# A change to a kernel

A Trainium2 kernel in Tile for eight cores. Each change is traced through the code before it is run; then its result is given, and at the end why.

## The inputs

From the reference program:

~~~python
D_MODEL = 1024
BATCH = 1
SEQ = 1024
DEPTH = 1
DEC_BATCH = 1
DEC_SEQ = 256
PAST_LEN = 128
D_PLE = 256
D_CONV = D_MODEL // 2
D_RWKV = D_MODEL // 2
HEAD_SIZE = 64
N_HEADS = D_RWKV // HEAD_SIZE
LORA_W = 64
LORA_A = 64
LORA_G = 128
D_FF = 11 * D_MODEL // 4
NORM_EPS = 1e-6
GN_EPS = HEAD_SIZE * 1e-5
IN_SIZES = (D_CONV, D_CONV, D_CONV, D_RWKV, D_RWKV, D_RWKV,
            LORA_W + LORA_A, LORA_W + LORA_A, LORA_G, D_MODEL, D_MODEL)
IN_COLS = sum(IN_SIZES)
kernel_name = 'hybrid_bidir_conv_rwkv7_encoder'
_drawn_inputs = setup_float32
def setup_float32(seed: int = 0) -> dict:
    key = jax.random.key(0)
    ks = iter(jax.random.split(key, 48))
    L = DEPTH
    def nrm(shape, scale):
        return scale * jax.random.normal(next(ks), shape, jnp.float32)
    def gain(shape):
        return 1.0 + nrm(shape, 0.05)
    return {
        'x_prompt': nrm((BATCH, SEQ, D_MODEL), 1.0),
        'x_sample': nrm((DEC_BATCH, DEC_SEQ, D_MODEL), 1.0),
        'p_prompt': nrm((DEPTH, BATCH, SEQ, D_PLE), 1.0),
        'p_sample': nrm((DEPTH, DEC_BATCH, DEC_SEQ, D_PLE), 1.0),
        'norm_mix_pre': gain((L, D_MODEL)),
        'norm_mix_post': gain((L, D_MODEL)),
        'norm_ffn_pre': gain((L, D_MODEL)),
        'norm_ffn_post': gain((L, D_MODEL)),
        'norm_ple_post': gain((L, D_MODEL)),
        'w_in': nrm((L, D_MODEL, IN_COLS), D_MODEL ** -0.5),
        'conv_w': nrm((L, 3, D_CONV), 3 ** -0.5),
        'conv_b': nrm((L, D_CONV), 0.02),
        'w_branch_a': nrm((L, D_CONV, D_MODEL), D_CONV ** -0.5),
        'shift_mu': jax.random.uniform(next(ks), (L, 2, LORA_W + LORA_A), jnp.float32, 0.2, 0.8),
        'decay_w0': -3.0 + nrm((L, 2, D_RWKV), 1.5),
        'decay_w2': nrm((L, 2, LORA_W, D_RWKV), 0.1),
        'iclr_a0': nrm((L, 2, D_RWKV), 0.5),
        'iclr_a2': nrm((L, 2, LORA_A, D_RWKV), LORA_A ** -0.5),
        'gate_g2': nrm((L, LORA_G, D_RWKV), LORA_G ** -0.5),
        'k_k': 0.85 + nrm((L, D_RWKV), 0.05),
        'k_a': 1.0 + nrm((L, D_RWKV), 0.05),
        'r_k': nrm((L, N_HEADS, HEAD_SIZE), 0.1),
        'gn_w': gain((L, D_RWKV)),
        'gn_b': nrm((L, D_RWKV), 0.02),
        'w_branch_b': nrm((L, D_RWKV, D_MODEL), D_RWKV ** -0.5),
        'w_out': nrm((L, D_MODEL, D_MODEL), D_MODEL ** -0.5),
        'w_up': nrm((L, D_MODEL, 2 * D_FF), D_MODEL ** -0.5),
        'ffn_conv_w': nrm((L, 3, 2 * D_FF), 3 ** -0.5),
        'ffn_conv_b': nrm((L, 2 * D_FF), 0.02),
        'w_down': nrm((L, D_FF, D_MODEL), D_FF ** -0.5),
        'w_ple': nrm((L, D_PLE, D_MODEL), D_PLE ** -0.5),
        'w_ple_gate': nrm((L, D_MODEL, D_MODEL), D_MODEL ** -0.5),
    }
def setup_float32(seed=0):
    import zlib
    import numpy as np
    out = dict(_drawn_inputs(seed))
    spreads = {}
    factors = {'conv_b': 4.466,
     'decay_w2': 3.699,
     'k_k': 3.633,
     'k_a': 3.395,
     'gn_w': 3.322,
     'gn_b': 8.0,
     'ffn_conv_b': 3.845}
    for name, (base, spread) in spreads.items():
        noise = np.random.default_rng([zlib.crc32(name.encode()), seed]).standard_normal(out[name].shape)
        drawn = base * np.exp(spread * noise) if base else spread * noise
        out[name] = __import__('jax').numpy.asarray(drawn.astype(out[name].dtype))
    for name, factor in factors.items():
        out[name] = (out[name] * factor).astype(out[name].dtype)
    return out
def setup_inputs():
    return {k: jnp.asarray(v).astype(jnp.bfloat16) for k, v in setup_float32(0).items()}
~~~

## The kernel

This version passes the check below. Parts that the changes do not touch are left out, as marked.

~~~python
# ... lines 1 to 3 stand in the diff
import concourse.bass as bass
from concourse import mybir
BF = mybir.dt.bfloat16
F32 = mybir.dt.float32
I32 = mybir.dt.int32
ACT = mybir.ActivationFunctionType
ALU = mybir.AluOpType
AX = mybir.AxisListType
P = 128
KO = 8
CDEC = math.exp(-0.5)
UW = 1288
NL = 166
LH = 168
NF = 164
# ... lines 19 to 34 left out
def _const_table():
# ... lines 36 to 38 left out
    parts = []
# ... lines 40 to 77 left out
def kernel(tc, ins, outs):
    nc = tc.nc
    V, S, G, T, SY = nc.vector, nc.scalar, nc.gpsimd, nc.tensor, nc.sync
    ctab, ccol = _const_table()
    cdram = nc.inline_tensor(ctab, name="ctab")
    mdram = nc.inline_tensor(_mask_table(), name="mtab")
    CW = ctab.shape[1]
    pid_s = nc.sync.partition_id()
    RG = [list(range(8))]
    def tt(eng, out, a, b, op):
        return eng.tensor_tensor(out, a, b, op)
    def rsqrt_newton(pool, out, x, shape, tag, iters=2):
        y = pool.tile(shape, F32, name=f"nwy_{tag}", tag=f"nwy{shape[-1]}", bufs=2)
        t = pool.tile(shape, F32, name=f"nwt_{tag}", tag=f"nwt{shape[-1]}", bufs=2)
        V.tensor_scalar(y[:].bitcast(I32), x.bitcast(I32), 1, None, ALU.logical_shift_right)
        V.tensor_scalar(y[:].bitcast(I32), y[:].bitcast(I32), -1.0, float(0x5F3759DF), ALU.mult, ALU.add)
        for it in range(iters):
            V.scalar_tensor_tensor(t[:], x, -0.5, y[:], ALU.mult, ALU.mult)
            tt(V, t[:], t[:], y[:], ALU.mult)
            dst = out if it == iters - 1 else y[:]
            V.scalar_tensor_tensor(dst, t[:], 1.5, y[:], ALU.add, ALU.mult)
    with (
# ... lines 100 to 105 stand in the diff
            return psp.tile(shape, dt, name="psw", tag="w", bufs=5)
        def psd(shape, dt=F32):
            return psp.tile(shape, dt, name="psd", tag="d", bufs=3)
        def psx(shape, dt=F32):
            cyc[0] += 1
            return psw(shape, dt) if cyc[0] % 8 < 5 else psd(shape, dt)
        ct = pp.tile([P, CW], BF, name="ct")
# ... lines 113 to 115 left out
        ident = cc("ident")
        u_own = pp.tile([P, KO, LH], BF, name="u_own")
        yb = pp.tile([P, 4, NL], BF, name="yb", tag="yb")
        tg = pp.tile([P, 16, NL], BF, name="tg")
        ma = pp.tile([P, KO, NL], BF, name="ma")
        xe = pp.tile([P, KO, LH], BF, name="xe")
        xo = xe[:, :, 1:167]
# ... lines 123 to 165 stand in the diff
                nc.sync.dma_start(out=xs[:, i, :], in_=src)
                if i == 1:
                    for q in range(3):
                        nc.sync.dma_start(
                            out=wA[:, :, 64 * q:64 * q + 64],
                            in_=w_in[:, bass.ds(pid_s * 64 + (1536 + 512 * q), 64)].rearrange("(ko ki) n -> ki ko n", ki=P),
                        )
            for nm, r0, n in (("norm_mix_post", 8, 8), ("norm_ffn_pre", 16, 8),
                              ("norm_ffn_post", 24, 8), ("norm_ple_post", 32, 8), ("conv_b", 52, 4)):
                nc.gpsimd.dma_start(out=v1[r0:r0 + n, :], in_=ins[nm][0].rearrange("(r c) -> r c", c=P))
            nc.gpsimd.dma_start(out=v1[40:52, :], in_=ins["conv_w"][0].rearrange("t (r c) -> (t r) c", c=P))
            hb = kp.tile([P, 5, 64], BF, name="hb")
# ... lines 178 to 194 stand in the diff
            T.transpose(pv[:, 0:58], v1[0:58, :], ident[0:58, 0:58])
            V.tensor_copy(vec[:], pv[:, 0:58])
            V.tensor_scalar(xb, xb, mk[:, 0:1], None, ALU.mult)
            xgs = kp.tile([P, 2, KO, LH], BF, name="xgs", tag="X1")
            xg, sqo = xgs[:, 0], xgs[:, 1]
            gpre = vec[:, 0:8].unsqueeze(2)
            pt = psd([P, KO, P], BF)
# ... lines 202 to 208 left out
            S.copy(xe[:, :, 130:168], pt2[:, :, 2:40])
            for h in range(2):
                hs_ = slice(4 * h, 4 * h + 4)
                tt(V, sqo[:, hs_, :], xe[:, hs_, :], xe[:, hs_, :], ALU.mult)
            tt(V, xg, xe[:], gpre.to_broadcast([P, KO, LH]), ALU.mult)
# ... lines 214 to 257 stand in the diff
                        T.transpose(pt[:, ko, :], xs[:, i, ko * P:(ko + 1) * P], ident)
                    V.tensor_copy(uT[:, :, 128 * i:128 * i + P], pt[:])
                ps = psw([P, 2, 192])
                for h in range(2):
                    c0 = 128 * (2 * i2 + h)
# ... lines 263 to 271 stand in the diff
            r_ = rkv[:, :, 0, :]
            k_ = rkv[:, :, 1, :]
            v_ = rkv[:, :, 2, :]
            def zl(i, d):
# ... lines 276 to 283 stand in the diff
                    for d in range(2):
                        T.matmul(ps[:, h, d, :], zl(2 * i2 + h, d), wl2[:, d, :], start=True, stop=False)
                        T.matmul(ps[:, h, d, :], cc("ones"), brow[:, d, :, :].rearrange("p a b -> p (a b)"), start=False, stop=True)
                S.activation(th[:, 2 * i2:2 * i2 + 2].rearrange("p i d a n -> p (i d a n)"), ps[:].rearrange("p a b c -> p (a b c)"), ACT.Tanh, scale=0.5)
                V.tensor_scalar(sig[:, 2 * i2:2 * i2 + 2].rearrange("p i d a n -> p (i d a n)"),
                                th[:, 2 * i2:2 * i2 + 2].rearrange("p i d a n -> p (i d a n)"), 0.5, 0.5, ALU.mult, ALU.add)
            pv2 = psd([P, 4, 64], BF)
# ... lines 291 to 296 stand in the diff
                for i in range(a, b):
                    T.matmul(ps[:, i - a, :], zl(i, 2), g2[:], start=True, stop=True)
                S.copy(gt[:, a:b, :], ps[:, 0:b - a, :])
            def hbc(q):
# ... lines 301 to 313 stand in the diff
            V.tensor_reduce(s10[:], sq[:], AX.X, ALU.add)
            V.tensor_scalar(s10[:], s10[:], 1e-24, None, ALU.max)
            rsqrt_newton(kp, rk10[:], s10[:], [P, 10], "kk", iters=3)
# ... lines 317 to 332 stand in the diff
                tt(V, kd[:, :, d, :], kka[:], asig[:, :, d, :], ALU.mult)
                tt(V, kd[:, :, d, :], kd[:, :, d, :], k1[:], ALU.add)
            eR = kp.tile([P, 4, 10, 2, 64], BF, name="eR", tag="Z")
            for i0, n in ((0, 4), (4, 4), (8, 2)):
                for q, (nm, sc) in enumerate((("tri_i", -CDEC), ("tri_x", -CDEC), ("tri_s", -CDEC))):
# ... lines 338 to 348 left out
                if d == 0:
                    return c
                return 7 - c if c < 8 else 17 - c
            for d in range(2):
# ... lines 353 to 359 stand in the diff
            for d in range(2):
                tt(V, PQKR[:, 0, :, d, :], nb[:, :, d, :], eR[:, 3, :, d, :], ALU.mult)
                tt(V, PQKR[:, 1, :, d, :], kd[:, :, d, :], eR[:, 3, :, d, :], ALU.mult)
                tt(V, PQKR[:, 2, :, d, :], kkr[:], eR[:, 1, :, d, :], ALU.mult)
                tt(V, PQKR[:, 3, :, d, :], r_, eR[:, 0, :, d, :], ALU.mult)
# ... lines 365 to 371 stand in the diff
                ps = psd([P, 3, LH])
                for q in range(3):
                    for ko in range(KO):
                        T.matmul(ps[:, q, :], wc[q][:, ko, 128 * j:128 * j + 128], u_own[:, ko, :], start=ko == 0, stop=ko == KO - 1)
                hs = kp.tile([P, LH], F32, name="hs", tag="hs", bufs=2)
# ... lines 377 to 402 left out
            fills = [lambda j=j: f_conv(j) for j in range(4)] + [lambda o=o: f_gate(o) for o in range(0, 16, 3)] + [lambda o=o: f_ba(o) for o in range(0, 8, 3)]
            def fill():
                if fills:
                    fills.pop(0)()
            TT = kp.tile([P, 10, 4, P], BF, name="TT", tag="W10")
            for c2 in range(5):
                pt = psw([P, 2, 4, P], BF)
# ... lines 410 to 417 left out
            GM = kp.tile([P, 2, 10, 4, P], BF, name="GM", tag="B20")
            for c in range(10):
                for d in range(2):
                    sl = slice(64 * d, 64 * d + 64)
                    ps = psw([P, 4, P])
                    rhs = TT[sl, c, 2:4, :].rearrange("p q t -> p (q t)")
# ... lines 424 to 430 stand in the diff
                        tt(G, gmo, gmo, cc("mask" + str(d)), ALU.mult)
                if c in (2, 5, 8):
                    fill()
            AA = kp.tile([P, 4, 2, 10, P], BF, name="AA", tag="U20")
            Ab = [AA[:, q] for q in range(2)]
            ATb = [AA[:, 2 + q] for q in range(2)]
            cgs = ((0, 4), (4, 4), (8, 2))
            for d in range(2):
                sl = slice(64 * d, 64 * d + 64)
                for c0, n in cgs:
                    ps = psw([P, 4, P])
                    for c in range(c0, c0 + n):
                        T.matmul(ps[:, c - c0, :], TT[sl, c, 2, :], TT[sl, c, 0, :], start=True, stop=True)
                    tt(V, Ab[0][:, d, c0:c0 + n, :], ps[:, 0:n, :], cc("maskA" + str(d)).unsqueeze(1).to_broadcast([P, n, P]), ALU.mult)
            for d in range(2):
                for a, b in ((0, 8), (8, 10)):
                    ps = psw([P, 8, 64])
# ... lines 448 to 453 stand in the diff
                ATo = ATb[j % 2]
                def AT(d, c):
                    return GM[:, d, c, 0, :] if j == 0 else ATb[(j + 1) % 2][:, d, c, :]
                for d in range(2):
                    for c0, n in cgs:
# ... lines 459 to 467 left out
                        if j < 5:
                            pa = psw([P, 4, P])
                            for c in range(c0, c0 + n):
                                T.matmul(pa[:, c - c0, :], AT(d, c), Ai[:, d, c, :], start=True, stop=True)
                            if (d * 3 + c0 // 4) % 2 == 0:
                                S.copy(Ao[:, d, c0:c0 + n, :], pa[:, 0:n, :])
# ... lines 474 to 487 stand in the diff
                ps = psw([P, 8, 64])
                pn = psw([P, 8, 64])
                for d in range(2):
                    pd = slice(64 * d, 64 * d + 64)
                    for c in range(a, b):
                        j = step_of(c, d) - a
                        T.matmul(ps[pd, j, :], XF[:, d, c, 0:64], Q2[:, c, d, :], start=True, stop=True)
                        T.matmul(pn[pd, j, :], K2[:, c, d, :], v_[:, c, :], start=True, stop=False)
                        T.matmul(pn[pd, j, :], Q2[:, c, d, :], XF[:, d, c, 64:128], start=False, stop=True)
                    tt(V, Mbd[pd, a:b, 64 * d:64 * d + 64], ps[pd, 0:b - a, :], dg[pd, a:b, :], ALU.add)
                m = b - a - 1
                tt(V, Nw[:, a:b - 1, :], pn[:, 0:m, :], wmd[:, a + 1:b, 0:1].to_broadcast([P, m, 64]), ALU.mult)
# ... lines 500 to 505 stand in the diff
                        V.tensor_copy(Sst[:, j + 1, :], Nw[:, j, :])
                    else:
                        ps = psw([P, 64])
                        T.matmul(ps[:], Mbd[:, j, :], Sst[:, j, :], start=True, stop=True)
                        V.scalar_tensor_tensor(Sst[:, j + 1, :], ps[:], wmd[:, j + 1, 0:1], Nw[:, j, :], ALU.mult, ALU.add)
# ... lines 511 to 590 stand in the diff
                for o in range(o0, o0 + no):
                    for h in range(4):
                        T.matmul(ps[:, o - o0, :], wbv[:, h, 128 * o:128 * o + 128], recv2[:, h, :], start=h == 0, stop=h == 3)
                V.scalar_tensor_tensor(mg[:, o0:o0 + no, :], tg[:, 8 + o0:8 + o0 + no, :], 1.0, ps[:, 0:no, :], ALU.add, ALU.mult)
                tt(V, mg[:, o0:o0 + no, :], mg[:, o0:o0 + no, :], ma[:, o0:o0 + no, :], ALU.add)
            def colsum_rstd(sqt, n, name):
# ... lines 597 to 606 stand in the diff
                mgt = fp.tile([P, KO, n], F32, name="mgt_" + name, tag="mgt", bufs=1)
                for o0 in range(0, 8, 3):
                    no = min(3, 8 - o0)
                    ps = psx([P, 3, n])
                    for o in range(o0, o0 + no):
# ... lines 612 to 616 left out
                rr = colsum_rstd(sqt, n, name)
                for h in range(2):
                    hs_ = slice(4 * h, 4 * h + 4)
# ... lines 620 to 622 left out
            proj_norm_res(lambda k, o: wo[o // 4][:, k, 128 * (o % 4):128 * (o % 4) + 128], lambda k: mg[:, k, :], KO, NL, 0.5, 8, xo, x1, "mix")
            sq2 = fp.tile([P, KO, NL], BF, name="sq2", tag="sqt", bufs=2)
            for h in range(2):
                S.activation(sq2[:, 4 * h:4 * h + 4, :], x1[:, 4 * h:4 * h + 4, :], ACT.Square)
            rr2 = colsum_rstd(sq2, NL, "ffn")
# ... lines 628 to 638 stand in the diff
                for g in range(2):
                    for ko in range(KO):
                        T.matmul(ps[:, g, :], wu[j // 2][:, g, ko, 128 * (j % 2):128 * (j % 2) + 128], u2[:, ko, :], start=ko == 0, stop=ko == KO - 1)
                hh = []
                for g in range(2):
                    cj = 22 * g + j
                    t = fp.tile([P, NF], F32, name=f"h{g}", tag=f"h{g}", bufs=3)
                    S.activation(t[:], ps[:, g, 1:165], ACT.Identity, bias=fcv[:, 3, cj:cj + 1], scale=fcv[:, 1, cj:cj + 1])
                    V.scalar_tensor_tensor(t[:], ps[:, g, 0:164], fcv[:, 0, cj:cj + 1], t[:], ALU.mult, ALU.add)
                    V.scalar_tensor_tensor(t[:], ps[:, g, 2:166], fcv[:, 2, cj:cj + 1], t[:], ALU.mult, ALU.add)
                    hh.append(t)
# ... lines 650 to 659 stand in the diff
            pw = fp.tile([P, KO, NF], BF, name="pw")
            for o0 in range(0, 8, 3):
                no = min(3, 8 - o0)
                ps = psx([P, 3, NF])
                for o in range(o0, o0 + no):
# ... lines 665 to 668 left out
            sq3 = fp.tile([P, KO, NF], BF, name="sq3", tag="sqt", bufs=2)
            for o0 in range(0, 8, 3):
                no = min(3, 8 - o0)
                ps = psx([P, 3, NF])
                for o in range(o0, o0 + no):
                    for k in range(KO):
                        T.matmul(ps[:, o - o0, :], wpg[o // 4][:, k, 128 * (o % 4):128 * (o % 4) + 128], x2b[:, k, :], start=k == 0, stop=k == KO - 1)
# ... lines 676 to 681 stand in the diff
                V.scalar_tensor_tensor(tq[:, ko, :], tq[:, ko, :], vec[:, 32 + ko:33 + ko], rr3[:], ALU.mult, ALU.mult)
            for h in range(2):
                tt(V, x3[:, 4 * h:4 * h + 4, :], tq[:, 4 * h:4 * h + 4, :], x2[:, 4 * h:4 * h + 4, :], ALU.add)
            fin = fp.tile([P, 1024], BF, name="fin")
            fins = fp.tile([32, 1024], BF, name="fins")
            pt = psx([P, KO, P], BF)
            pt2 = psx([32, KO, P], BF)
            for ko in range(KO):
                T.transpose(pt[:, ko, :], x3[:, ko, 0:128], ident)
                T.transpose(pt2[:, ko, :], x3[:, ko, 132:164], ident)
            S.copy(fin[:], pt[:].rearrange("p a b -> p (a b)"))
            V.tensor_copy(fins[:], pt2[:].rearrange("p a b -> p (a b)"))
            ev = fp.tile([P, 8, 1024], BF, name="ev")
            evs = fp.tile([32, 8, 1024], BF, name="evs")
            with tc.collective(replica_groups=RG, shared_outs=[ev[:], evs[:]], sems=2) as cx:
                s1, s2 = cx.sems
                i1 = cx.remote_dma_broadcast_einops(ev[:], fin[:], remote_sem=s1, repeat="R p f -> S p R f")
                i2 = cx.remote_dma_broadcast_einops(evs[:], fins[:], remote_sem=s2, repeat="R p f -> S p R f")
                cx.wait_inc(s1, i1, acquire=[ev[:]])
                cx.wait_inc(s2, i2, acquire=[evs[:]])
            nc.sync.dma_start(out=outs[0][0].rearrange("(r p) f -> p r f", p=P), in_=ev[:])
            nc.scalar.dma_start(out=outs[1][0].rearrange("(r p) f -> p r f", p=32), in_=evs[:])
~~~

## The check

Each version is built for the chip and then run in the instruction-level simulator with its race detector on. The run must end, and the outputs must be finite and agree with the reference within bounds. A version can fail by a data race, a semaphore race, a deadlock, NaN or inf, wrong values, a read of memory that it has not written, or a refusal by the build. The simulator fills memory that was never written with NaN and refuses most reads of bytes that still belong to an earlier tile. Tile gives a tile its slot at its first write; tiles of one tag take their slots in the order in which the code first writes them, while other ready work may be reordered; a deadlock over slots is found when the kernel is built. The race detector takes semaphore waits and drains, with what follows from them, as order. Queue order serves between TensorE's matmuls and transposes, except in the row-tile case below; on another engine it does not order a compute instruction's write after an earlier compute instruction's read, whatever the distance. It also counts as data races, when nothing orders them, two engines on one PSUM bank and 32-partition quadrant, reads included; two matmuls from different row tiles of one tiling mode into one bank and quadrant; and two Pool instructions in which different Q7 cores both read or both write the same 16 partitions, the cores being counted from each operand's start partition. A wait on an engine's compute instruction covers its earlier compute instructions. Most reads of SBUF or PSUM bytes last written under another tensor's name are refused, padding included.

## Change 1, to the kernel above

~~~diff
--- before.py
+++ after.py
@@ -1,3 +1,4 @@
+import contextlib
 import math
 import ml_dtypes
 import numpy as np
@@ -100,6 +101,7 @@
         tc.sbuf_pool(name="pers", bufs=1) as pp,
         tc.sbuf_pool(name="wts", bufs=1) as wp,
         tc.psum_pool(name="ps", bufs=1) as psp,
+        contextlib.ExitStack() as ctx,
     ):
         cyc = [0]
         def psw(shape, dt=F32):
@@ -123,43 +125,49 @@
         pT = pp.tile([P, 2, NF], BF, name="pT")
         vec = pp.tile([P, 58], F32, name="vec")
         fcv = pp.tile([P, 4, 44], F32, name="fcv")
-        obp = pp.tile([P, 1284], BF, name="obp")
         send = pp.tile([P, 8, NL], BF, name="send")
         recv = pp.tile([P, 8, NL], BF, name="recv")
         bcon = pp.tile([P, 4], F32, name="bcon")
         V.memset(bcon[:, 0:1], 1e-6)
-        G.memset(obp[:], 0.0)
         G.memset(send[:], 0.0)
         WB = 5
         wq = []
-        def wblk(src3, parts=P, pool=None, tag="wblk", bufs=WB):
+        def wblk(src3, parts=P, pool=None, tag="wblk", bufs=WB, after=None):
             t = (pool or wp).tile([P, 4096], BF, name="wblk", tag=tag, bufs=bufs)
             a, b = src3.shape[1], src3.shape[2]
+            if after is not None:
+                G.tensor_copy(t[0:1, 0:1], after)
             v = t[0:parts, 0:a * b].rearrange("p (a b) -> p a b", a=a)
             nc.sync.dma_start(out=v, in_=src3)
             return v
         w_in = ins["w_in"][0]
         def win_cols(c0, n):
             return w_in[:, c0:c0 + n].rearrange("(ko ki) n -> ki ko n", ki=P)
-        with tc.sbuf_pool(name="wkv", bufs=1) as kp:
+        kp_cm = tc.sbuf_pool(name="wkv", bufs=1, side="left")
+        kp = kp_cm.__enter__()
+        ka_cm = tc.sbuf_pool(name="wkva", bufs=1, side="right")
+        ka = ka_cm.__enter__()
+        if True:
             uT = kp.tile([P, KO, 1280], BF, name="uT", tag="U20")
             xab = kp.tile([P, 2, 1024], BF, name="xab", tag="X0")
             xa, xb = xab[:, 0, :], xab[0:40, 1, :]
-            mk = kp.tile([40, 1], BF, name="mk")
+            mk = ka.tile([40, 1], BF, name="mk")
             xpd, xsd = ins["x_prompt"][0], ins["x_sample"][0]
             nc.sync.dma_start(out=xa, in_=xpd[bass.ds(pid_s * 128, 128), :])
-            nc.scalar.dma_start(out=ct[:], in_=cdram[:, :])
+            nc.scalar.dma_start(out=ct[:, 0:P], in_=cdram[:, 0:P])
             nc.sync.dma_start(out=xb[0:2, :], in_=xpd[bass.ds((pid_s * 128 + 1022) % 1024, 2), :])
             nc.sync.dma_start(out=xb[2:4, :], in_=xpd[bass.ds((pid_s * 128 + 128) % 1024, 2), :])
             nc.sync.dma_start(out=xb[4:6, :], in_=xsd[bass.ds((pid_s * 32 + 254) % 256, 2), :])
             nc.sync.dma_start(out=xb[6:38, :], in_=xsd[bass.ds(pid_s * 32, 32), :])
             nc.sync.dma_start(out=xb[38:40, :], in_=xsd[bass.ds((pid_s * 32 + 32) % 256, 2), :])
             nc.sync.dma_start(out=mk[:], in_=mdram[bass.ds(pid_s * 40, 40), :])
-            v1 = kp.tile([64, P], BF, name="v1")
+            v1 = ka.tile([64, P], BF, name="v1")
             nc.scalar.dma_start(out=v1[0:8, :], in_=ins["norm_mix_pre"][0].rearrange("(r c) -> r c", c=P))
             nc.scalar.dma_start(out=v1[56:58, :], in_=ins["shift_mu"][0])
             wA = kp.tile([P, KO, 576], BF, name="wA", tag="W10")
             nc.scalar.dma_start(out=wA[:, :, 192:576], in_=win_cols(3072, 384))
+            nc.scalar.dma_start(out=ct[:, P:], in_=cdram[:, P:])
+            S.activation(bcon[:, 1:2], bcon[:, 0:1], ACT.Sqrt)
             xs = kp.tile([P, 10, 1024], BF, name="xs", tag="B20")
             for i in range(10):
                 src = ins["x_prompt"][0, 128 * i:128 * (i + 1), :] if i < 8 else ins["x_sample"][0, 128 * (i - 8):128 * (i - 7), :]
@@ -178,17 +186,17 @@
             for q, nm in enumerate(("k_k", "k_a", "r_k", "gn_w", "gn_b")):
                 src = ins[nm][0:1, 0, :] if nm == "r_k" else ins[nm][0:1, :]
                 nc.sync.dma_start(out=hb[:, q, :], in_=src.to_broadcast([P, 64]))
-            wl2 = kp.tile([P, 2, P], BF, name="wl2")
-            brow = kp.tile([P, 2, 2, 64], BF, name="brow")
+            wl2 = ka.tile([P, 2, P], BF, name="wl2")
+            brow = ka.tile([P, 2, 2, 64], BF, name="brow")
             V.memset(wl2[:], 0.0)
             V.memset(brow[:], 0.0)
             nc.sync.dma_start(out=wl2[0:64, :, 0:64], in_=ins["decay_w2"][0].rearrange("d k n -> k d n"))
             nc.sync.dma_start(out=wl2[64:128, :, 64:128], in_=ins["iclr_a2"][0].rearrange("d k n -> k d n"))
             nc.sync.dma_start(out=brow[0:1, :, 0, :], in_=ins["decay_w0"][0:1, :, :])
             nc.sync.dma_start(out=brow[0:1, :, 1, :], in_=ins["iclr_a0"][0:1, :, :])
-            g2 = kp.tile([P, 64], BF, name="g2")
+            g2 = ka.tile([P, 64], BF, name="g2")
             nc.sync.dma_start(out=g2[:], in_=ins["gate_g2"][0])
-            v2 = kp.tile([44, 4, P], BF, name="v2")
+            v2 = ka.tile([44, 4, P], BF, name="v2")
             nc.sync.dma_start(out=v2[:, 0:3, :], in_=ins["ffn_conv_w"][0].rearrange("t (r c) -> r t c", c=P))
             nc.sync.dma_start(out=v2[:, 3, :], in_=ins["ffn_conv_b"][0].rearrange("(r c) -> r c", c=P))
             pv = psd([P, 64], BF)
@@ -214,44 +222,46 @@
             ps = psd([P, LH])
             for ko in range(KO):
                 T.matmul(ps[:], cc("ones"), sqo[:, ko, :], start=ko == 0, stop=ko == KO - 1)
-            rso = kp.tile([P, LH], F32, name="rso")
-            S.activation(rso[:], ps[:], ACT.Sqrt, bias=bcon[:, 0:1], scale=1.0 / 1024)
-            V.reciprocal(rso[:], rso[:])
-            for h in range(2):
-                hs_ = slice(4 * h, 4 * h + 4)
-                tt(V, u_own[:, hs_, :], xg[:, hs_, :], rso[:].unsqueeze(1).to_broadcast([P, 4, LH]), ALU.mult)
             omu = kp.tile([P, 2], F32, name="omu")
             V.tensor_scalar(omu[:], vec[:, 56:58], -1.0, 1.0, ALU.mult, ALU.add)
             zps = psd([P, 3, LH])
             for d in range(3):
                 for ko in range(KO):
-                    T.matmul(zps[:, d, :], wA[:, ko, 192 + 128 * d:320 + 128 * d], u_own[:, ko, :], start=ko == 0, stop=ko == KO - 1)
-            zs = kp.tile([P, 3, NF], BF, name="zs")
-            zq = kp.tile([P, 2, NF], F32, name="zq")
+                    T.matmul(zps[:, d, :], wA[:, ko, 192 + 128 * d:320 + 128 * d], xg[:, ko, :], start=ko == 0, stop=ko == KO - 1)
+            rso = ka.tile([P, LH], F32, name="rso")
+            S.activation(rso[:], ps[:], ACT.Sqrt, bias=bcon[:, 0:1], scale=1.0 / 1024)
+            V.reciprocal(rso[:], rso[:])
+            zn = ka.tile([P, 3, LH], F32, name="zn")
+            tt(V, zn[:], zps[:], rso[:].unsqueeze(1).to_broadcast([P, 3, LH]), ALU.mult)
+            zs = ka.tile([P, 3, NF], BF, name="zs")
+            zq = ka.tile([P, 2, NF], F32, name="zq")
             for d in range(2):
                 sh = 1 if d == 0 else 3
-                S.activation(zq[:, d, :], zps[:, d, 2:166], ACT.Copy, scale=omu[:, d:d + 1])
-                V.scalar_tensor_tensor(zs[:, d, :], zps[:, d, sh:sh + NF], vec[:, 56 + d:57 + d], zq[:, d, :], ALU.mult, ALU.add)
+                S.activation(zq[:, d, :], zn[:, d, 2:166], ACT.Copy, scale=omu[:, d:d + 1])
+                V.scalar_tensor_tensor(zs[:, d, :], zn[:, d, sh:sh + NF], vec[:, 56 + d:57 + d], zq[:, d, :], ALU.mult, ALU.add)
             S.activation(zs[0:64, 0:2, :], zs[0:64, 0:2, :], ACT.Tanh)
-            S.activation(zs[:, 2, :], zps[:, 2, 2:166], ACT.Tanh, scale=0.5)
+            S.activation(zs[:, 2, :], zn[:, 2, 2:166], ACT.Tanh, scale=0.5)
             V.tensor_scalar(zs[:, 2, :], zs[:, 2, :], 0.5, 0.5, ALU.mult, ALU.add)
             zr = kp.tile([P, 8, 3, NF], BF, name="zr", tag="Z")
             with tc.collective(replica_groups=RG, shared_outs=[zr[:]], sems=1) as cx:
                 (zsem,) = cx.sems
                 inc = cx.remote_dma_broadcast_einops(zr[:].rearrange("p r a f -> p r (a f)"), zs[:].rearrange("p a f -> p (a f)"), remote_sem=zsem, repeat="R p f -> S p R f")
                 cx.wait_inc(zsem, inc, acquire=[zr[:]])
-            zsm = kp.tile([P, 3, 8, 32], BF, name="zsm")
+            for h in range(2):
+                hs_ = slice(4 * h, 4 * h + 4)
+                tt(V, u_own[:, hs_, :], xg[:, hs_, :], rso[:].unsqueeze(1).to_broadcast([P, 4, LH]), ALU.mult)
+            zsm = ka.tile([P, 3, 8, 32], BF, name="zsm")
             for d in range(3):
                 G.tensor_copy(zsm[:, d, :, :], zr[:, :, d, 132:164])
             wAs = wA
             for ko in range(KO):
-                G.tensor_scalar(wA[:, ko, 0:192], wA[:, ko, 0:192], vec[:, ko:ko + 1], None, ALU.mult)
+                V.tensor_scalar(wA[:, ko, 0:192], wA[:, ko, 0:192], vec[:, ko:ko + 1], None, ALU.mult)
             ss = kp.tile([P, 10], F32, name="ss")
             rs = kp.tile([P, 10], F32, name="rs")
             rkv = kp.tile([P, 10, 3, 64], BF, name="rkv")
             for i2 in range(5):
                 for i in (2 * i2, 2 * i2 + 1):
-                    junk = kp.tile([P, 1024], BF, name="junk", tag="junk", bufs=1)
+                    junk = ka.tile([P, 1024], BF, name="junk", tag="junk", bufs=1)
                     S.activation(junk[:], xs[:, i, :], ACT.Square, accum_out=ss[:, i:i + 1])
                     pt = psw([P, KO, P], BF)
                     for ko in range(KO):
@@ -263,9 +273,8 @@
                     for ko in range(KO):
                         T.matmul(ps[:, h, :], uT[:, ko, c0:c0 + P], wAs[:, ko, 0:192], start=ko == 0, stop=ko == KO - 1)
                 sl2 = slice(2 * i2, 2 * i2 + 2)
-                ms2 = kp.tile([P, 2], F32, name="ms2", tag="ms2", bufs=2)
-                V.tensor_scalar(ms2[:], ss[:, sl2], 1.0 / 1024, 1e-6, ALU.mult, ALU.add)
-                rsqrt_newton(kp, rs[:, sl2], ms2[:], [P, 2], f"x{i2}", iters=3)
+                S.activation(rs[:, sl2], ss[:, sl2], ACT.Sqrt, bias=bcon[:, 0:1], scale=1.0 / 1024)
+                V.reciprocal(rs[:, sl2], rs[:, sl2])
                 for h in range(2):
                     i = 2 * i2 + h
                     S.activation(rkv[:, i, :, :].rearrange("p q n -> p (q n)"), ps[:, h, :], ACT.Copy, scale=rs[:, i:i + 1])
@@ -276,8 +285,8 @@
                 if i < 8:
                     return zr[:, i, d, 0:128]
                 return zsm[:, d, 4 * (i - 8):4 * (i - 7), :].rearrange("p a b -> p (a b)")
-            th = kp.tile([P, 10, 2, 2, 64], F32, name="th", tag="A10")
-            sig = kp.tile([P, 10, 2, 2, 64], BF, name="sig")
+            th = ka.tile([P, 10, 2, 2, 64], F32, name="th", tag="A10")
+            sig = ka.tile([P, 10, 2, 2, 64], BF, name="sig")
             for i2 in range(5):
                 ps = psw([P, 2, 2, 128])
                 for h in range(2):
@@ -291,6 +300,17 @@
             for q in range(4):
                 T.transpose(pv2[:, q, 0:44], v2[:, q, :], ident[0:44, 0:44])
             V.tensor_copy(fcv[:], pv2[:, :, 0:44])
+            pa_ = ka.tile([P, 256], BF, name="pa_")
+            pb_ = ka.tile([32, 256], BF, name="pb_")
+            nc.sync.dma_start(out=pa_[:], in_=ins["p_prompt"][0, 0])
+            nc.sync.dma_start(out=pb_[:], in_=ins["p_sample"][0, 0])
+            G.memset(pT[:], 0.0)
+            pt = psd([P, 2, 160], BF)
+            for q in range(2):
+                T.transpose(pt[:, q, 0:128], pa_[:, q * P:(q + 1) * P], ident)
+                T.transpose(pt[:, q, 128:160], pb_[:, q * P:(q + 1) * P], ident[0:32, 0:32])
+            V.tensor_copy(pT[:, :, 0:128], pt[:, :, 0:128])
+            V.tensor_copy(pT[:, :, 132:164], pt[:, :, 128:160])
             gt = kp.tile([P, 10, 64], BF, name="gt")
             for a, b in ((0, 8), (8, 10)):
                 ps = psw([P, 8, 64])
@@ -301,13 +321,13 @@
                 return hb[:, q, :].unsqueeze(1).to_broadcast([P, 10, 64])
             def d2(ap):
                 return ap.unsqueeze(2).to_broadcast([P, 10, 2, 64])
-            kkr = kp.tile([P, 10, 64], BF, name="kkr")
-            kka = kp.tile([P, 10, 64], BF, name="kka")
-            k1 = kp.tile([P, 10, 64], BF, name="k1")
-            sq = kp.tile([P, 10, 64], F32, name="sq")
+            kkr = ka.tile([P, 10, 64], BF, name="kkr")
+            kka = ka.tile([P, 10, 64], BF, name="kka")
+            k1 = ka.tile([P, 10, 64], BF, name="k1")
+            sq = ka.tile([P, 10, 64], F32, name="sq")
             bv = kp.tile([P, 10, 64], BF, name="bv")
-            s10 = kp.tile([P, 10], F32, name="s10")
-            rk10 = kp.tile([P, 10], F32, name="rk10")
+            s10 = ka.tile([P, 10], F32, name="s10")
+            rk10 = ka.tile([P, 10], F32, name="rk10")
             b10 = kp.tile([P, 10], F32, name="b10")
             tt(V, kkr[:], k_, hbc(0), ALU.mult)
             tt(V, sq[:], kkr[:], kkr[:], ALU.mult)
@@ -317,16 +337,18 @@
             tt(V, kkr[:], kkr[:], rk10[:].unsqueeze(2).to_broadcast([P, 10, 64]), ALU.mult)
             tt(G, kka[:], k_, hbc(1), ALU.mult)
             tt(G, k1[:], k_, kka[:], ALU.subtract)
-            rk = kp.tile([P, 10, 64], BF, name="rk")
+            rk = ka.tile([P, 10, 64], BF, name="rk")
             tt(G, rk[:], r_, k_, ALU.mult)
             tt(G, sq[:], rk[:], hbc(2), ALU.mult)
             V.tensor_reduce(b10[:], sq[:], AX.X, ALU.add)
             tt(G, bv[:], v_, b10[:].unsqueeze(2).to_broadcast([P, 10, 64]), ALU.mult)
             tt(G, bv[:], bv[:], hbc(4), ALU.add)
-            nb = kp.tile([P, 10, 2, 64], BF, name="nb")
-            kd = kp.tile([P, 10, 2, 64], BF, name="kd")
+            tt(G, bv[:], bv[:], gt[:], ALU.mult)
+            tt(G, gt[:], gt[:], hbc(3), ALU.mult)
+            nb = ka.tile([P, 10, 2, 64], BF, name="nb")
+            kd = ka.tile([P, 10, 2, 64], BF, name="kd")
             asig = sig[:, :, :, 1, :]
-            nkk = kp.tile([P, 10, 64], BF, name="nkk")
+            nkk = ka.tile([P, 10, 64], BF, name="nkk")
             V.tensor_scalar(nkk[:], kkr[:], -1.0, None, ALU.mult)
             for d in range(2):
                 tt(V, nb[:, :, d, :], nkk[:], asig[:, :, d, :], ALU.mult)
@@ -353,7 +375,7 @@
                 for c in range(10):
                     T.matmul(ps[64 * d:64 * d + 64, step_of(c, d), :], sig[:, c, d, 0, :], cc("ind" + str(d)), start=True, stop=True)
             S.activation(wmd[:], ps[:], ACT.Exp, scale=-CDEC)
-            PQKR = kp.tile([P, 4, 10, 2, 64], BF, name="PQKR", tag="A10")
+            PQKR = ka.tile([P, 4, 10, 2, 64], BF, name="PQKR", tag="A10")
             Q2 = kp.tile([P, 10, 2, 64], BF, name="Q2")
             K2 = kp.tile([P, 10, 2, 64], BF, name="K2")
             X = [kp.tile([P, 2, 10, P], BF, name=f"X{q}", tag=f"X{q}") for q in range(2)]
@@ -365,7 +387,7 @@
                 G.tensor_copy(X[0][:, d, :, 0:64], PQKR[:, 2, :, d, :])
                 tt(G, Q2[:, :, d, :], nb[:, :, d, :], eR[:, 2, :, d, :], ALU.mult)
                 tt(G, K2[:, :, d, :], kd[:, :, d, :], eR[:, 2, :, d, :], ALU.mult)
-            wc = [wblk(win_cols(512 * q, 512)) for q in range(3)]
+            wc = [wblk(win_cols(512 * q, 512), after=zr[0:1, 0, 0, 0:1] if q == 0 else None) for q in range(3)]
             wg = []
             wa = []
             def f_conv(j):
@@ -424,7 +446,7 @@
                     T.matmul(ps[:, 0:2, :].rearrange("p q t -> p (q t)"), TT[sl, c, 0, :], rhs, start=True, stop=True)
                     T.matmul(ps[:, 2:4, :].rearrange("p q t -> p (q t)"), TT[sl, c, 1, :], rhs, start=True, stop=True)
                     gmo, pso = GM[:, d, c].rearrange("p q t -> p (q t)"), ps[:].rearrange("p q t -> p (q t)")
-                    if (c + d) % 2 == 0:
+                    if (c + d) % 2 == 0 or c >= 7:
                         tt(V, gmo, pso, cc("mask" + str(d)), ALU.mult)
                     else:
                         S.copy(gmo, pso)
@@ -448,6 +470,8 @@
                     for c in range(a, b):
                         T.matmul(ps[:, c - a, :], GM[:, d, c, 2, :], v_[:, c, :], start=True, stop=True)
                     S.copy(X[0][:, d, a:b, 64:128], ps[:, 0:b - a, :])
+            ka_cm.__exit__(None, None, None)
+            wup = ctx.enter_context(tc.sbuf_pool(name="wup", bufs=1, side="right", reuse_waits="tile"))
             for j in range(7):
                 Xi, Xo = X[j % 2], X[(j + 1) % 2]
                 Ai, Ao = Ab[j % 2], Ab[(j + 1) % 2]
@@ -474,14 +498,15 @@
                             else:
                                 V.tensor_copy(Ao[:, d, c0:c0 + n, :], pa[:, 0:n, :])
                     fill()
+            while fills:
+                fill()
             XF = X[1]
-            zpo = kp.tile([P, 6, 640], F32, name="zpo", tag="Z")
+            zpo = kp.tile([P, 5, 640], F32, name="zpo", tag="Z")
             Mbd = zpo[:, 0, :].bitcast(BF).rearrange("p (j k) -> p j k", k=P)
             Re = zpo[:, 1, :].bitcast(BF).rearrange("p (j k) -> p j k", k=P)
             Nw = zpo[:, 2, :].rearrange("p (j k) -> p j k", k=64)
             dg = zpo[:, 3, :].rearrange("p (j k) -> p j k", k=64)
-            yc = zpo[:, 4, :].rearrange("p (j k) -> p j k", k=64)
-            y2a = zpo[:, 5, :].rearrange("p (j k) -> p j k", k=64)
+            y2a = zpo[:, 4, :].rearrange("p (j k) -> p j k", k=64)
             G.memset(Mbd[:], 0.0)
             tt(G, dg[:], cc("id64").unsqueeze(1).to_broadcast([P, 10, 64]), wmd[:, :, 1:2].to_broadcast([P, 10, 64]), ALU.mult)
             for a, b in ((0, 8), (8, 10)):
@@ -500,6 +525,8 @@
             Sst = kp.tile([P, 10, 64], BF, name="Sst")
             Sall = kp.tile([P, 10, 64], BF, name="Sall")
             G.memset(Sall[:], 0.0)
+            S.activation(bcon[:, 1:2], XF[:, 1, 9, 0:1], ACT.Square)
+            S.activation(bcon[:, 1:2], bcon[:, 1:2], ACT.Ln, bias=bcon[:, 0:1])
             for a, b in ((0, 8), (8, 10)):
                 for j in range(a, b - 1):
                     if j == a:
@@ -511,80 +538,93 @@
                     cb = a + b - 1 - (j + 1)
                     G.tensor_copy(Sall[0:64, j + 1, :], Sst[0:64, j + 1, :])
                     G.tensor_copy(Sall[64:128, cb, :], Sst[64:128, j + 1, :])
-            while fills:
-                fill()
-            for c0, n in cgs:
+            for c0, n in ((8, 2), (0, 4), (4, 4)):
                 ps = psw([P, 4, P])
                 for d in range(2):
                     for c in range(c0, c0 + n):
                         T.matmul(ps[64 * d:64 * d + 64, c - c0, :], XF[:, d, c, 0:64], GM[:, d, c, 1, :], start=True, stop=True)
                 tt(V, Re[:, c0:c0 + n, :], ps[:, 0:n, :], TT[:, c0:c0 + n, 3, :], ALU.add)
-            for a, b in ((0, 8), (8, 10)):
+            for a, b in ((8, 10), (0, 8)):
+                n = b - a
                 ps = psw([P, 8, 64])
                 for c in range(a, b):
                     o = ps[:, c - a, :]
-                    T.matmul(o, GM[:, 0, c, 3, :], v_[:, c, :], start=True, stop=False)
+                    T.matmul(o, GM[:, 0, c, 3, :], v_[:, c, :], start=c == a, stop=False)
                     T.matmul(o, GM[:, 1, c, 3, :], v_[:, c, :], start=False, stop=False)
                     T.matmul(o, GM[:, 0, c, 1, :], XF[:, 0, c, 64:128], start=False, stop=False)
                     T.matmul(o, GM[:, 1, c, 1, :], XF[:, 1, c, 64:128], start=False, stop=False)
-                    T.matmul(o, Re[:, c, :], Sall[:, c, :], start=False, stop=True)
-                n = b - a
+                for c in range(a, b):
+                    T.matmul(ps[:, c - a, :], Re[:, c, :], Sall[:, c, :], start=False, stop=c == b - 1)
                 mu = kp.tile([P, 8], F32, name="mu", tag="mu", bufs=2)
+                m2 = kp.tile([P, 8], F32, name="m2", tag="m2", bufs=2)
                 va = kp.tile([P, 8], F32, name="va", tag="va", bufs=2)
                 rv = kp.tile([P, 8], F32, name="rv", tag="rv", bufs=2)
-                V.tensor_reduce(mu[:, 0:n], ps[:, 0:n, :], AX.X, ALU.add)
+                psn = ps[:, 0:n, :]
+                y2 = y2a[:, a:b, :]
+                S.activation(y2, psn, ACT.Square)
+                V.tensor_reduce(mu[:, 0:n], psn, AX.X, ALU.add)
                 V.tensor_scalar(mu[:, 0:n], mu[:, 0:n], 1.0 / 64, None, ALU.mult)
-                y = yc[:, a:b, :]
-                tt(V, y, ps[:, 0:n, :], mu[:, 0:n].unsqueeze(2).to_broadcast([P, n, 64]), ALU.subtract)
-                y2 = y2a[:, a:b, :]
-                S.activation(y2[:, 0:n, :], y, ACT.Square)
-                V.tensor_reduce(va[:, 0:n], y2[:, 0:n, :], AX.X, ALU.add)
-                V.tensor_scalar(va[:, 0:n], va[:, 0:n], 1.0 / 64, 64e-5, ALU.mult, ALU.add)
-                rsqrt_newton(kp, rv[:, 0:n], va[:, 0:n], [P, n], f"gn{a}")
-                tt(V, y, y, rv[:, 0:n].unsqueeze(2).to_broadcast([P, n, 64]), ALU.mult)
-                tt(V, y, y, hb[:, 3, :].unsqueeze(1).to_broadcast([P, n, 64]), ALU.mult)
-                tt(V, y, y, bv[:, a:b, :], ALU.add)
+                tt(V, m2[:, 0:n], mu[:, 0:n], mu[:, 0:n], ALU.mult)
+                V.tensor_reduce(va[:, 0:n], y2, AX.X, ALU.add)
+                V.scalar_tensor_tensor(va[:, 0:n], va[:, 0:n], 1.0 / 64, m2[:, 0:n], ALU.mult, ALU.subtract)
+                V.tensor_scalar(va[:, 0:n], va[:, 0:n], 0.0, 64e-5, ALU.max, ALU.add)
+                S.activation(rv[:, 0:n], va[:, 0:n], ACT.Ln)
+                S.activation(rv[:, 0:n], rv[:, 0:n], ACT.Exp, scale=-0.5)
+                V.scalar_tensor_tensor(m2[:, 0:n], mu[:, 0:n], -1.0, rv[:, 0:n], ALU.mult, ALU.mult)
+                yn = kp.tile([P, 8, 64], BF, name="yn", tag="yn", bufs=2)
+                nv = 5 if n == 8 else 0
+                if nv:
+                    tt(V, y2[:, 0:nv, :], ps[:, 0:nv, :], mu[:, 0:nv].unsqueeze(2).to_broadcast([P, nv, 64]), ALU.subtract)
+                    tt(V, yn[:, 0:nv, :], y2[:, 0:nv, :], rv[:, 0:nv].unsqueeze(2).to_broadcast([P, nv, 64]), ALU.mult)
+                for c in range(nv, n):
+                    S.activation(yn[:, c, :], ps[:, c, :], ACT.Identity, bias=m2[:, c:c + 1], scale=rv[:, c:c + 1])
                 yo = kp.tile([P, 8, 2, 64], BF, name="yo", tag="yo", bufs=2)
-                tt(V, yo[:, 0:n, 0, :], y, gt[:, a:b, :], ALU.mult)
-                tt(G, yo[:, 0:n, 1, :], y, gt[:, a:b, :], ALU.mult)
+                tt(V, yn[:, 0:n, :], yn[:, 0:n, :], gt[:, a:b, :], ALU.mult)
+                tt(V, yo[:, 0:n, :, :], yn[:, 0:n, :].unsqueeze(2).to_broadcast([P, n, 2, 64]), bv[:, a:b, :].unsqueeze(2).to_broadcast([P, n, 2, 64]), ALU.add)
                 po = psw([P, 8, P], BF)
                 for c in range(n):
                     T.transpose(po[:, c, :], yo[:, c, :, :].rearrange("p a n -> p (a n)"), ident)
-                o0 = 1 if a == 0 else 1027
-                S.copy(obp[:, o0:o0 + 128 * n], po[:, 0:n, :].rearrange("p c t -> p (c t)"))
-            for q in range(8):
-                V.tensor_copy(send[:, q, 0:130], obp[:, 128 * q:128 * q + 130])
-                V.tensor_copy(send[:, q, 132:166], obp[:, 1026 + 32 * q:1060 + 32 * q])
-            pa_ = kp.tile([P, 256], BF, name="pa_")
-            pb_ = kp.tile([32, 256], BF, name="pb_")
-            nc.sync.dma_start(out=pa_[:], in_=ins["p_prompt"][0, 0])
-            nc.sync.dma_start(out=pb_[:], in_=ins["p_sample"][0, 0])
-            G.memset(pT[:], 0.0)
-            pt = psd([P, 2, 160], BF)
-            for q in range(2):
-                T.transpose(pt[:, q, 0:128], pa_[:, q * P:(q + 1) * P], ident)
-                T.transpose(pt[:, q, 128:160], pb_[:, q * P:(q + 1) * P], ident[0:32, 0:32])
-            V.tensor_copy(pT[:, :, 0:128], pt[:, :, 0:128])
-            V.tensor_copy(pT[:, :, 132:164], pt[:, :, 128:160])
+                if n == 8:
+                    S.copy(send[:, 0:4, 1:129], po[:, 0:4, :])
+                    V.tensor_copy(send[:, 4:8, 1:129], po[:, 4:8, :])
+                    V.tensor_copy(send[:, 1:8, 0:1], po[:, 0:7, 127:128])
+                    V.tensor_copy(send[:, 0:7, 129:130], po[:, 1:8, 0:1])
+                else:
+                    pf = po[:, 0:2, :].rearrange("p c (q t) -> p (c q) t", t=32)
+                    V.tensor_copy(send[:, :, 133:165], pf)
+                    V.tensor_copy(send[:, 1:8, 132:133], pf[:, 0:7, 31:32])
+                    V.tensor_copy(send[:, 0:7, 165:166], pf[:, 1:8, 0:1])
+        kp_cm.__exit__(None, None, None)
         wbv = wblk(ins["w_branch_b"][0].rearrange("(ko ki) n -> ki ko n", ki=P))
         wo = [wblk(ins["w_out"][0][:, 512 * q:512 * q + 512].rearrange("(ko ki) n -> ki ko n", ki=P)) for q in range(2)]
+        wu = []
+        for q in range(5):
+            t = wup.tile([P, 2, KO, 256], BF, name="wu", tag="wu", bufs=5)
+            for g in range(2):
+                c0 = 2816 * g + 256 * q
+                nc.sync.dma_start(out=t[:, g], in_=ins["w_up"][0][:, c0:c0 + 256].rearrange("(ko ki) n -> ki ko n", ki=P))
+            wu.append(t)
         with tc.collective(replica_groups=RG, shared_outs=[recv[:]], sems=1) as cx:
             (rsem,) = cx.sems
             inc = cx.remote_dma_broadcast_einops(recv[:], send[:], remote_sem=rsem, rearrange="R p S f -> S p R f")
             cx.wait_inc(rsem, inc, acquire=[recv[:]])
-        with tc.sbuf_pool(name="post", bufs=1, reuse_waits="tile") as fp:
-            wu = []
-            for q in range(11):
-                t = fp.tile([P, 2, KO, 256], BF, name="wu", tag="wu", bufs=6)
+        with tc.sbuf_pool(name="post", bufs=1, side="left", reuse_waits="tile") as fp:
+            mg = fp.tile([P, KO, NL], BF, name="mg")
+            recv2 = pp.tile([P, 4, NL], BF, name="recv2", tag="yb")
+            rv4 = recv[:].rearrange("p (q two) f -> p q two f", two=2)
+            V.tensor_copy(recv2[0:64], rv4[0:64, :, 0, :])
+            V.tensor_copy(recv2[64:128], rv4[64:128, :, 1, :])
+            for q in range(5, 11):
+                if q < 9:
+                    t = fp.tile([P, 2, KO, 256], BF, name="wu", tag="wu2", bufs=4)
+                    if q == 5:
+                        V.tensor_copy(t[0:1, 0, 0, 0:1], recv2[0:1, 0, 0:1])
+                else:
+                    t = wup.tile([P, 2, KO, 256], BF, name="wu", tag="wu", bufs=5)
                 for g in range(2):
                     c0 = 2816 * g + 256 * q
                     nc.sync.dma_start(out=t[:, g], in_=ins["w_up"][0][:, c0:c0 + 256].rearrange("(ko ki) n -> ki ko n", ki=P))
                 wu.append(t)
-            mg = fp.tile([P, KO, NL], BF, name="mg")
-            recv2 = pp.tile([P, 4, NL], BF, name="recv2", tag="yb")
-            rv4 = recv[:].rearrange("p (q two) f -> p q two f", two=2)
-            V.tensor_copy(recv2[0:64], rv4[0:64, :, 0, :])
-            S.copy(recv2[64:128], rv4[64:128, :, 1, :])
             for o0 in range(0, 8, 3):
                 no = min(3, 8 - o0)
                 ps = psx([P, 3, NL])
@@ -597,10 +637,9 @@
                 ps = psx([P, n])
                 for ko in range(KO):
                     T.matmul(ps[:], cc("ones"), sqt[:, ko, :], start=ko == 0, stop=ko == KO - 1)
-                ms = fp.tile([P, n], F32, name="ms_" + name, tag="ms", bufs=2)
-                V.tensor_scalar(ms[:], ps[:], 1.0 / 1024, 1e-6, ALU.mult, ALU.add)
                 rr = fp.tile([P, n], F32, name="rr_" + name, tag="rr", bufs=2)
-                rsqrt_newton(fp, rr[:], ms[:], [P, n], name)
+                S.activation(rr[:], ps[:], ACT.Ln, bias=bcon[:, 0:1], scale=1.0 / 1024)
+                S.activation(rr[:], rr[:], ACT.Exp, scale=-0.5)
                 return rr
             def proj_norm_res(wfun, rhsf, nk, n, scale, gcol, res, out, name):
                 sqt = fp.tile([P, KO, n], BF, name="sq_" + name, tag="sqt", bufs=2)
@@ -628,11 +667,12 @@
             u2 = fp.tile([P, KO, NL], BF, name="u2")
             for ko in range(KO):
                 V.scalar_tensor_tensor(u2[:, ko, :], x1[:, ko, :], vec[:, 16 + ko:17 + ko], rr2[:], ALU.mult, ALU.mult)
+            S.activation(bcon[:, 1:2], rr2[:, 0:1], ACT.Gelu_apprx_tanh)
             hid = fp.tile([P, 22, NF], BF, name="hid")
             wd = []
             for q in range(6):
                 n = 4 if q < 5 else 2
-                kw = {} if q < 5 else dict(pool=fp, tag="wu", bufs=6)
+                kw = {} if q < 5 else dict(pool=wup, tag="wu", bufs=5)
                 wd.append(wblk(ins["w_down"][0][512 * q:512 * q + 128 * n, :].rearrange("(ko ki) n -> ki ko n", ki=P), **kw))
             for j in range(22):
                 ps = psx([P, 2, NL])
@@ -650,10 +690,13 @@
                 ge = fp.tile([P, NF], F32, name="ge", tag="ge", bufs=3)
                 S.activation(ge[:], hh[0][:], ACT.Gelu_apprx_tanh)
                 tt(G, hid[:, j, :], ge[:], hh[1][:], ALU.mult)
+            S.activation(bcon[:, 1:2], hid[:, 21, 0:1], ACT.Square)
+            S.activation(bcon[:, 1:2], bcon[:, 1:2], ACT.Ln, bias=bcon[:, 0:1])
             x2 = fp.tile([P, KO, NF], F32, name="x2")
             proj_norm_res(lambda k, o: wd[k // 4][:, k % 4, 128 * o:128 * o + 128], lambda k: hid[:, k, :], 22, NF, 1.0, 24, x1[:, :, 1:165], x2, "dn")
             wpg = [wblk(ins["w_ple_gate"][0][:, 512 * q:512 * q + 512].rearrange("(ko ki) n -> ki ko n", ki=P)) for q in range(2)]
             wpl = wblk(ins["w_ple"][0].rearrange("(ko ki) n -> ki ko n", ki=P))
+            S.activation(bcon[:, 1:2], x2[:, 0, 0:1], ACT.Tanh)
             x2b = fp.tile([P, KO, NF], BF, name="x2b")
             for h in range(2):
                 S.copy(x2b[:, 4 * h:4 * h + 4, :], x2[:, 4 * h:4 * h + 4, :])
@@ -676,6 +719,7 @@
                 S.activation(tq[:, o0:o0 + no, :], ps[:, 0:no, :], ACT.Tanh, scale=0.5)
                 V.scalar_tensor_tensor(tq[:, o0:o0 + no, :], tq[:, o0:o0 + no, :], 1.0, pw[:, o0:o0 + no, :], ALU.add, ALU.mult)
                 S.activation(sq3[:, o0:o0 + no, :], tq[:, o0:o0 + no, :], ACT.Square)
+            S.activation(bcon[:, 1:2], sq3[:, 7, 0:1], ACT.Ln, bias=bcon[:, 0:1])
             rr3 = colsum_rstd(sq3, NF, "ple")
             x3 = fp.tile([P, KO, NF], BF, name="x3")
             for ko in range(KO):
~~~

### Trace

1. The hunks in order.
- Imports and the `with` header: `contextlib` and an `ExitStack` named `ctx`.
- Setup: `obp` is dropped; `wblk` gains `after`; `wkv` is split into `kp` (left) and `ka` (right); `ct` loads in two pieces; a Sqrt warm-up writes `bcon[:, 1:2]`.
- Small constants move to `ka`.
- `zps` is formed from `xg` and normalised afterwards through `zn`; `u_own` moves behind the collective; the `wA` scaling moves from Pool to Vector; `rs` uses Sqrt plus reciprocal.
- `th` and `sig` go to `ka`, and the `pa_`/`pT` block moves up.
- `bv` and `gt` are folded with the gate and `gn_w`.
- `PQKR` goes to `ka`; `wc[0]` takes `after=zr...`; the GM masking choice changes.
- `ka` closes and `wup` opens on the right; `zpo` drops from 6 rows to 5.
- Warm-ups; group norm and `send` are rewritten; `kp` closes.
- `wu` is split: 5 slots in `wup`, 4 in `fp` under `wu2`.
- `colsum_rstd` uses Ln and Exp; the tail of `wd` comes from `wup`; more warm-ups.

2. Scaling after the product. `zps` contracts `xg` over channels, and `rso` depends only on the column, since the all-ones product leaves the same sum on every partition. So `zn = zps * rso` equals the old value. `zps` is 3*168*4 = 2016 bytes, one bank. The new `tt` has one PSUM input, which is legal. `u_own` is written before `wc` consumes it, and `xg` keeps its X1 slot until that read.

3. Does `after=zr[0:1, 0, 0, 0:1]` close a cycle? `eR` has tag Z, `zr` holds that single slot, and `eR` is written earlier in the code. So `eR` must follow the Pool copy. That copy needs only `zr` and the first `wblk` slot, free from the start; it needs nothing from `eR`. Ready work may be reordered, so the copy can go ahead. No cycle appears. The DMA then overwrites the copied element, an ordinary tracked write.

4. Uses after `ka` closes. Its tiles are `mk, v1, wl2, brow, g2, v2, rso, zn, zs, zq, zsm, junk, th/PQKR, sig, pa_, pb_, kkr, kka, k1, sq, s10, rk10, rk, nb, kd, nkk`. Printed code after the exit reads `Q2, K2, wmd, TT, GM, XF, bv, gt, hb`, none of them in `ka`. Fill bodies are partly left out; `while fills: fill()` now drains them before `kp` closes.

5. Group-norm accumulation. `ps` is [P,8,64] fp32, one whole bank. `start=c == a` clears the bank's bits once; for c = a+1 the first product finds clear bits and overwrites, then three add. The `Re` loop adds onto set bits: for a=0, c=0, 3 and 7 alike. The Trainium skill's PSUM page allows exactly this pattern for disjoint columns. All these products write 128 partitions.

6. Statistics and folding. `va = sum/64 - mu²`, floored at zero, plus 64e-5, so Ln stays finite. `m2` becomes `-mu*rv`; columns 0:5 go through Vector and 5:8 through Scalar for n=8, and all through Scalar for n=2. `bv *= gt` reads the old `gt`, then `gt *= gn_w`; the sum is `yn*gn_w*gt + bv*gt`, as before.

7. `send` edges. Old block q took columns 128q to 128q+129 of a padded row. New: `send[:, 1:8, 0:1]` from token 127 of the preceding block, `send[:, 0:7, 129:130]` from token 0 of the following one; q=0 column 0 and q=7 column 129 keep the memset zero. The sample part splits 2*128 into 8*32, with edges at 132 and 165. These match. `po` reads by Scalar and Vector share a bank, which Tile serialises.

8. Warm-ups: each Ln input is a square plus 1e-6, and column 0 of `bcon` is untouched. XF is X[1] after j=6, so column 9 is written.

9. Weight slots. q=0..4 fill `wup`, q=5..8 fill `wu2`, and q=9, 10 reuse slots 0 and 1 after j=0..3. `wbv` and `wo`, which those products need, are issued earlier on the Sync queue. The `wd` tail takes slot 2 after j=4, 5. No wait loops back.

10. Is there room in the first phase? `ka` adds up to about 41.5 KB, `wup` is 5*8192 = 40960, so `wup` fits in what `ka` vacates. `obp` (2568) and one `zpo` row (2560) are gone, against about 4 KB of `zn` and `yn`. This phase does not grow.

11. Is there room in the second phase, where `pp`, `wp`, `wup` and `fp` are all live? Bytes per partition, printed tiles only:
- `fp`: mg 2656, mgt 5312, sqt 2*2656 = 5312, rr 2*664 = 1328, u2 2656, hid 7216, h0 and h1 6*656 = 3936, ge 3*656 = 1968, x2 5248, pw 2624, x2b 2624, x3 2624, fin and fins 4096, ev and evs 32768, wu2 4*8192 = 32768. Sum 113136.
- `wup` 40960 and `wp` 5*8192 = 40960. Running sum 195056.
- `pp` without `ct`: u_own 2688, yb 1328, tg 5312, ma 2656, xe 2688, pT 656, vec 232, fcv 704, send 2656, recv 2656, bcon 16. Sum 21592, total 216648.
- `ct` holds at least ident, ones, two 512-wide masks and two maskA: 1536 columns, 3072 bytes. Total 219720.
- `x1` and `tq` have unprinted definitions; at 2 bytes they add 5280, making about 225000.

The Trainium skill's SBUF page gives 224 KiB less 16 KiB of descriptor scratch, 212992 bytes. The total is over even without the unseen tiles.

12. Does the same count admit the old version? Old `wu` took 49152, where the new pair takes 73728. The old version also had `ms` (1328), Newton temporaries (about 5280) and `obp` (2568). The new total is therefore some 15400 higher; the old one lands near 209600 with 2-byte `x1` and `tq`, inside 212992. The count is consistent, and the old margin was only a few KiB. No printed tag sharing merges `ev`, `evs` or `hid` with anything else.

13. Weighing. Arithmetic, slots, accumulation and halo copies hold. The one finding is space: 9 weight slots of 8 KiB beside an unshrunk `fp`, exceeding usable SBUF by about 12 KB. It would be met at the build, on every schedule. Doubt remains over how the builder lays out pools and what limit it enforces. The forecast is a refusal for lack of space.

Verdict before the run: the build refuses it (chance of passing: 39 in 100).

### Result

The version was refused by the build.

~~~text
ValueError: Not enough space for pool "post" with 115.84375 kb per partition, max_allocated=0 in MemoryType.SB. There was 102.03125 kb per partition left
Pool allocated at kernel.py:694
~~~

## Trying a fix

Step 11 found this. The message asks 115.84375 KiB (118624 bytes) for "post" against 102.03125 (104480): 14144 over. The four `wu2` slots cost 32768. Keeping two frees 16384; three would not suffice. Tiles 7 and 8 move to `wup`, whose early slots empty first.

~~~diff
--- before.py
+++ after.py
@@ -616,6 +616,6 @@
             V.tensor_copy(recv2[64:128], rv4[64:128, :, 1, :])
             for q in range(5, 11):
-                if q < 9:
-                    t = fp.tile([P, 2, KO, 256], BF, name="wu", tag="wu2", bufs=4)
+                if q < 7:
+                    t = fp.tile([P, 2, KO, 256], BF, name="wu", tag="wu2", bufs=2)
                     if q == 5:
                         V.tensor_copy(t[0:1, 0, 0, 0:1], recv2[0:1, 0, 0:1])
~~~

"post" falls to 102240 bytes, leaving 2240 of the 104480. Tiles 7 to 10 reuse `wup` slots 0 to 3 after products that need only tiles 0 to 3; the `wd` tail follows in slot 4 after j=8 and 9, so no wait loops back. Seven slots remain against the old six. The refusal came before any simulation, so a race or wrong value elsewhere may still show; the trace found none. Chance of passing: 77 in 100.

The patched version passed the check.

The pass confirms that `post` fits with two `wu2` slots; the patched version was not run on a chip. The patch cures the shortage but gives up two of the nine `w_up` slots and the early loading of tiles 7 and 8. Those tiles now wait for `wup` slots 0 and 1. Cutting slots from `wup` instead would also free space, at the price of tiles fetched before the collective. The move of tiles 7 and 8 was not tested apart from the smaller count.

## Why change 1 failed

The deciding rule comes from the build: pools live together share one partition's bytes, so a pool opened later gets what the others leave. `wup`, opened inside the first phase, stays live beside `post`. The passing kernel had no such pool: all its `w_up` tiles rotated through six slots of one tag in `post`, and the bytes that the change drops elsewhere do not pay for three more.

On a chip. The build refuses this version, so no program exists and nothing reaches a chip.

The trace in hindsight. The forecast was right; step 11 decided it, adding up the pools live together, and its printed sums recount: 113136 for `fp`, 21592 for `pp` without `ct`.

Step 13 is false in "beside an unshrunk `fp`": `fp` lost `ms` (1328), the Newton tiles (5280) and, going from six `wu` slots to four `wu2`, another 16384, 22992 in all. The growth comes from `wup`'s 40960. Its "by about 12 KB" is low; the shortage is 14144 bytes.

Step 4 names `hb` wrongly: the change removes the `hb[:, 3, :]` product from the group norm, so no printed line after the exit of `ka` reads `hb`; this does no harm. Step 11 guessed 2 bytes for the unprinted `x1` and `tq`, and a floor for `ct`. For that reason step 12's "a few KiB" is too high: about 15400 bytes of growth against that shortage leave the old kernel a margin of little more than 1 KiB. The result settles the doubt in step 13 about the pool layout and the limit enforced: the shortage is real. The patched version's pass fits the steps that found the new weight slots free of a waiting cycle.

To carry over. When a change opens a pool beside others, keeps one open longer or adds slots to one, add up in bytes every pool open at that point, counting a tile with few partitions at its full per-partition size.
